# A change to a kernel

A Trainium2 kernel in Tile for eight cores. Each change is traced through the code before it is run; then its result is given, and at the end why.

## The inputs

From the reference program:

~~~python
D_MODEL = 1024
BATCH = 1
SEQ = 1024
DEPTH = 1
HEAD_DIM = 64
NSA_HEADS = 8
NSA_KV_HEADS = 2
NSA_GROUP = NSA_HEADS // NSA_KV_HEADS
CMP_BLOCK = 32
CMP_STRIDE = 16
CMP_HIDDEN = 256
SLC_BLOCK = 64
N_SELECT = 16
WINDOW = 512
NSA_Q_BLOCK = 64
N_BRANCH = 3
CONV_CHANNELS = 256
CONV_WIDTH = 31
GLA_HEADS = 4
GLA_KEY_DIM = 128
GLA_VALUE_DIM = 256
GLA_GATE_RANK = 16
GLA_TAU = 16.0
GLA_CHUNK = 64
REL_BUCKETS = 32
REL_MAX_DIST = 128
D_FF = -(-8 * D_MODEL // (3 * 256)) * 256
PLE_DIM = 256
EPS = 1e-6
NEG = -1e30
BIG = 1e30
D_MIX = NSA_HEADS * HEAD_DIM + CONV_CHANNELS + GLA_VALUE_DIM
IN_SPLITS = (
    NSA_HEADS * HEAD_DIM,
    NSA_KV_HEADS * HEAD_DIM, NSA_KV_HEADS * HEAD_DIM,
    NSA_KV_HEADS * HEAD_DIM, NSA_KV_HEADS * HEAD_DIM,
    NSA_KV_HEADS * HEAD_DIM, NSA_KV_HEADS * HEAD_DIM,
    NSA_HEADS * N_BRANCH,
    2 * CONV_CHANNELS,
    GLA_KEY_DIM, GLA_KEY_DIM, GLA_VALUE_DIM,
    GLA_GATE_RANK,
    GLA_VALUE_DIM,
)
D_IN = sum(IN_SPLITS)
~~~

The reference program's inputs, by name, type and shape, before any split over the cores:

~~~text
x: bfloat16 [1, 1024, 1024]
p: bfloat16 [1, 1, 1024, 256]
rel_bias: bfloat16 [32, 8]
mix_norm_g: bfloat16 [1, 1024]
w_in: bfloat16 [1, 1024, 2600]
w_out: bfloat16 [1, 1024, 1024]
cmp_pos_k: bfloat16 [1, 32, 64]
cmp_w1_k: bfloat16 [1, 2048, 256]
cmp_b1_k: bfloat16 [1, 256]
cmp_w2_k: bfloat16 [1, 256, 64]
cmp_pos_v: bfloat16 [1, 32, 64]
cmp_w1_v: bfloat16 [1, 2048, 256]
cmp_b1_v: bfloat16 [1, 256]
cmp_w2_v: bfloat16 [1, 256, 64]
conv_w: bfloat16 [1, 31, 256]
conv_b: bfloat16 [1, 256]
conv_ln_g: bfloat16 [1, 256]
conv_ln_b: bfloat16 [1, 256]
gla_w_alpha: bfloat16 [1, 16, 128]
gla_b_alpha: bfloat16 [1, 128]
gla_norm_g: bfloat16 [1, 256]
ffn_norm_g: bfloat16 [1, 1024]
ffn_w_gate: bfloat16 [1, 1024, 2816]
ffn_w_up: bfloat16 [1, 1024, 2816]
ffn_w_down: bfloat16 [1, 2816, 1024]
ple_norm_g: bfloat16 [1, 1024]
ple_w_gate: bfloat16 [1, 1024, 1024]
ple_w_proj: bfloat16 [1, 256, 1024]
final_norm_g: bfloat16 [1024]
~~~

## The kernel

This version passes the check below. Lines that stand in the diff are not repeated here, as marked.

~~~python
import math
import numpy as np
import ml_dtypes
import concourse.bass as bass
import concourse.tile as tile
from concourse import mybir
BF = mybir.dt.bfloat16
F32 = mybir.dt.float32
ACT = mybir.ActivationFunctionType
OP = mybir.AluOpType
AX = mybir.AxisListType
ALL8 = ("core_a", "core_b", "hbm")
GROUPS = [list(range(8))]
EPS = 1e-6
NEG = -1e30
from contextlib import ExitStack
NW = 10
NL = 5
def input_shard_spec():
    return {
        "x": (None, ALL8, None),
        "p": (None, None, ALL8, None),
        "rel_bias": (None, ALL8),
        "cmp_w1_k": (None, None, ALL8),
        "cmp_w1_v": (None, None, ALL8),
        "cmp_b1_k": (None, ALL8),
        "cmp_b1_v": (None, ALL8),
    }
def _bucket(d):
    n = np.maximum(d, 0)
    nf = np.maximum(n, 1).astype(np.float32)
    large = 16 + (np.log(nf / np.float32(16)) / np.float32(math.log(8.0)) * np.float32(16)).astype(np.int32)
    return np.where(n < 16, n, np.minimum(large, 31))
def _consts():
    bf = ml_dtypes.bfloat16
    i = np.arange(128)
    ident = (i[:, None] == i[None, :]).astype(np.float32)
    j128 = (i[:, None] + i[None, :] == 127).astype(np.float32)
    j63 = (i[:, None] + i[None, :] == 62).astype(np.float32)
    wk = np.where(i[None, :] >= i[:, None], NEG, 0.0)
    wq = np.where(i[:, None] >= i[None, :], NEG, 0.0)
    same = (i[:, None] // 64) == (i[None, :] // 64)
    tri = (same & (i[:, None] <= i[None, :])).astype(np.float32)
    cb = np.concatenate([ident, j128, j63, wk, wq, tri], axis=1).astype(bf)
    lo = (same & (i[:, None] > i[None, :])).astype(np.float32)
    cf = np.concatenate([tri / 16.0, lo / 16.0], axis=1).astype(np.float32)
    d = np.arange(2048) - 1023
    b = _bucket(d)
    oh = np.zeros((33, 2048), np.float32)
    oh[b, np.arange(2048)] += 1.0
    oh[31, :] -= 1.0
    oh[:, d < 0] = 0.0
    oh[32, d < 0] = NEG
    ind = np.zeros((3, 2, 1024), np.float32)
    ind[0, 0] = 1.0
    ind[1, 1] = 1.0
    ind[2, 0, 0:63] = 1.0
    return cb, cf, oh.astype(bf), ind.astype(bf)
def kernel(tc, ins, outs):
    nc = tc.nc
    V, S, P, T, Y = nc.vector, nc.scalar, nc.gpsimd, nc.tensor, nc.sync
    cb_np, cf_np, oh_np, ind_np = _consts()
    cb_d = nc.inline_tensor(cb_np, name="c_bf")
    cf_d = nc.inline_tensor(cf_np, name="c_f32")
    oh_d = nc.inline_tensor(oh_np, name="c_oh")
    ind_d = nc.inline_tensor(ind_np, name="c_ind")
    w3 = ins["w_in"][0].rearrange("(k p) c -> p k c", p=128)
    out = outs[0]
    vtab = nc.dram_tensor("vtab", [2048], BF)
    es = ExitStack()
    es.enter_context(tc.manual_schedule())
    main = es.enter_context(tc.tile_pool(name="main", bufs=1))
    wk = es.enter_context(tc.tile_pool(name="wk", bufs=2))
    wts = es.enter_context(tc.tile_pool(name="wts", bufs=1))
# ... lines 75 to 84 stand in the diff
        t = wts.tile(shape, BF, tag="w", bufs=NW, name=name)
        Y.dma_start(out=t[:], in_=src)
        return t
    def colsrc(nm, c0, n):
# ... lines 89 to 94 stand in the diff
    WK, WQ, TRI = cb[:, 384:512], cb[:, 512:640], cb[:, 640:768]
    ident = cb[:, 0:128]
    def bcast(eng, nm, n, src):
# ... lines 98 to 106 stand in the diff
    C2 = wload(w3[:, :, 0:512], [128, 8, 512], "C2")
    vecs = main.tile([128, 128], BF, name="vecs")
    V.memset(vecs[:], 0.0)
    P.dma_start(out=vecs[64:126, :], in_=ins["conv_w"][0].rearrange("l (h c) -> (l h) c", h=2))
    P.dma_start(out=vecs[32:64, 0:64], in_=ins["cmp_pos_k"][0])
# ... lines 112 to 129 stand in the diff
        Y.dma_start(out=scr[gates_n[0]:gates_n[0] + 1, 0:ap.shape[-1]], in_=ap)
        gates_n[0] += 1
    mhalf = main.tile([128, 8], F32, name="mhalf")
    V.memset(mhalf[:], -0.5)
    pidv = V.partition_id()
    def rstd_of(sumsq, n, scale, w=1):
        t = wk.tile([128, w], F32, tag="rs%d" % w, bufs=4, name="rs")
        V.tensor_scalar(t[:], sumsq, scale, EPS, OP.mult, OP.add)
        r = wk.tile([128, w], F32, tag="rr%d" % w, bufs=4, name="rr")
        P.tensor_tensor(r[:], t[:], mhalf[:, 0:w], OP.pow)
        return r
    KV = at_.tile([128, 2, 8, 128], BF, name="KV")
    QK = at_.tile([128, 3, 8, 128], BF, name="QK")
    Vsw = at_.tile([128, 8, 134], BF, name="Vsw")
    HR = at_.tile([64, 8, 64], BF, name="HR")
    GA = at_.tile([128, 8, 130], F32, name="GA")
    HH = at_.tile([128, 9, 2, 32], BF, name="HH")
    RN = main.tile([128, 8, 64], BF, name="RN")
    V.memset(QK[64:128], 0.0)
    V.memset(QK[64:65, 1, :, :], 1.0)
# ... lines 150 to 155 stand in the diff
    col_cm = tc.collective(
        replica_groups=GROUPS, sems=7,
        shared_outs=[KV[:], QK[0:64], Vsw[:], HR[:], GA[:], HH[:, 1:9], RN[:]])
    col = col_cm.__enter__()
    sems = list(col.sems)
    def xch(k, o, i, acquire, **kw):
        inc = col.remote_dma_broadcast_einops(o, i, remote_sem=sems[k], **kw)
        col.wait_inc(sems[k], inc, acquire=[acquire])
    hn = wk.tile([128, 1024], BF, tag="hn", bufs=2, name="hn")
    junk = wk.tile([128, 1024], BF, tag="junk", bufs=1, name="junk")
    ss = wk.tile([128, 1], F32, tag="ss", bufs=4, name="ss")
# ... lines 167 to 174 stand in the diff
        V.tensor_tensor(o[:, 0:5, :], p_[:, 0:640].rearrange("p (a b) -> p a b", a=5),
                        gcols[:, 0:5].unsqueeze(2).to_broadcast([128, 5, 128]), OP.mult)
        for k in range(5, 8):
            S.activation(o[:, k, :], p_[:, k * 128:(k + 1) * 128], ACT.Copy, scale=gcols[:, k:k + 1])
        return o
    pt = bank(BF, name="pt_vecA")
    T.transpose(pt[:, 0:128], vecA[:], ident)
    colA = main.tile([128, 8], F32, name="colA")
    V.tensor_copy(colA[:], pt[:, 0:8])
    xT = transp(hn, colA[:], "xT")
    pt = bank(BF, name="pt_vec")
    T.transpose(pt[:, 0:128], vecs[:], ident)
    cols = main.tile([128, 128], F32, name="cols")
    V.tensor_copy(cols[:], pt[:, 0:128])
    posT = main.tile([128, 32], BF, name="posT")
    V.tensor_copy(posT[:], cols[:, 32:64])
    C3 = wts.tile([128, 8, 512], BF, tag="w", bufs=NW, name="C3")
# ... lines 192 to 207 stand in the diff
        for h in range(2):
            mm(pv[0:1, h * 512:h * 512 + 512], rel[:], oh[:, c * 1024 + h * 512:c * 1024 + h * 512 + 512], True, True)
        if c == 0:
            S.copy(vrow[:, c * 1024:(c + 1) * 1024], pv[0:1, :])
        else:
            V.tensor_copy(vrow[:, c * 1024:(c + 1) * 1024], pv[0:1, :])
    S.dma_start(out=vtab[:].rearrange("(a b) -> a b", a=1), in_=vrow[:])
    HT = at_.tile([128, 256], BF, name="HT")
    HC = at_.tile([128, 1024], BF, name="HC")
    vt = vtab[:]
    V.memset(HC[:], 0.0)
    Y.dma_start(out=HT[:], in_=bass.AP(tensor=vt.tensor, offset=896, ap=[[1, 128], [1, 256]]))
    Y.dma_start(out=HC[0:63, :], in_=bass.AP(tensor=vt.tensor, offset=0, ap=[[16, 63], [1, 1024]]))
    cf = main.tile([128, 256], F32, name="cf")
    P.dma_start(out=cf[:], in_=cf_d[:, :])
    walpha = main.tile([16, 128], BF, name="walpha")
    P.dma_start(out=walpha[:], in_=ins["gla_w_alpha"][0])
    balpha = bcast(P, "balpha", 128, ins["gla_b_alpha"][0:1, :])
    W2 = at_.tile([64, 8, 2, 64], BF, name="W2")
    V.memset(W2[0:32, :, 1, :], 0.0)
# ... lines 228 to 234 stand in the diff
    def proj(o, w, c0):
        for k in range(8):
            mm(o, w[:, k, c0:c0 + o.shape[0]], xT[:, k, :], k == 0, k == 7)
    pk = bank(name="pkv")
    proj(pk[:, 0:128], C0, 0)
    proj(pk[:, 128:256], C0, 128)
    pkv = pk[:, 0:256].rearrange("p (a b) -> p a b", a=2)
    V.tensor_copy(skv[0:64, 0, :], pkv[0:64, 0, :])
    S.copy(skv[64:128, 1, :], pkv[64:128, 1, :])
# ... lines 244 to 250 stand in the diff
        src = pk[g * 64:g * 64 + 64, 0:256].rearrange("p (a b) -> p a b", a=2).unsqueeze(1).to_broadcast([64, 4, 2, 128])
        if g == 0:
# ... lines 253 to 259 stand in the diff
        mm(pv[:, 128:280], xT[:, k, :], C1[:, k, 256:408], k == 0, k == 7)
    eg = wk.tile([128, 24], F32, tag="eg", name="eg")
    S.activation(eg[:], pv[:, 256:280], ACT.Tanh, scale=0.5)
    for g in range(2):
        src = pv[:, 0:256].rearrange("p (t g d) -> p t g d", t=2, g=2)[:, :, g, :].unsqueeze(1).to_broadcast([128, 4, 2, 64])
        dst = sv[:, g * 4:g * 4 + 4, 0:130].rearrange("p s (t d) -> p s t d", t=2)[:, :, :, 0:64]
        if g == 0:
            S.copy(dst, src)
# ... lines 268 to 274 stand in the diff
    S.activation(sqk[:, 0:8:2, 0, :], pq3[0:64], ACT.Copy, scale=0.125)
# ... lines 276 to 296 stand in the diff
    fg, fu, fd, wpg = [None] * 6, [None] * 6, [None] * 6, [None] * 2
    def ldg(c, ld=wload):
        n = 512 if c < 5 else 256
        fg[c] = ld(colsrc("ffn_w_gate", c * 512, n), [128, 8, n], "fg%d" % c)
    def ldu(c, ld=wload):
        n = 512 if c < 5 else 256
        fu[c] = ld(colsrc("ffn_w_up", c * 512, n), [128, 8, n], "fu%d" % c)
    def ldd(c, ld=wload):
        n = 4 if c < 5 else 2
        fd[c] = ld(ins["ffn_w_down"][0].rearrange("(k p) c -> p k c", p=128)[:, c * 4:c * 4 + n, :], [128, n, 1024], "fd%d" % c)
    pb = bank(name="pbias")
    for l in range(32):
        mm(pb[0:64, 0:1], WB[:, l, :], posT[:, l:l + 1], l == 0, l == 31)
    hb = main.tile([64, 1], F32, name="hb")
    V.tensor_tensor(hb[:], pb[0:64, 0:1], cols[0:64, 0:1], OP.add)
# ... lines 312 to 318 stand in the diff
    hx = wk.tile([64, 2, 63], F32, tag="hx", name="hx")
    V.tensor_scalar(hx[:], phv, hb[:], 0.5, OP.add, OP.mult)
    he = wk.tile([64, 2, 63], F32, tag="he", name="he")
    S.activation(he[:], hx[:], ACT.Tanh)
    for g in range(2):
# ... lines 324 to 394 stand in the diff
            mm(pgr[:, 0:256], xT[:, k, :], C4[:, k, 16:272], k == 0, k == 7)
# ... lines 396 to 402 stand in the diff
        Sx = at_.tile([128, 17, 64], F32, name="Sx")
        V.memset(Sx[:, 0, :], 0.0)
        for n in range(15):
# ... lines 406 to 424 stand in the diff
        for h in range(4):
            mm(po[:, h * 64:h * 64 + 64], aT[:, h, :], gv[:, h * 64:h * 64 + 64], False, h == 3, True)
        o2 = wk.tile([128, 256], F32, tag="o2", bufs=1, name="o2")
        S.copy(o2[:], po[:, 0:256])
        osq = wk.tile([128, 256], F32, tag="osq", bufs=1, name="osq")
        V.tensor_tensor(osq[:], o2[:], o2[:], OP.mult)
        oss = main.tile([128, 4], F32, name="oss")
        V.tensor_reduce(oss[:], osq[:].rearrange("p (a b) -> p a b", a=4), AX.X, OP.add)
        orr = rstd_of(oss[:], 4, 1.0 / 64, w=4)
        V.tensor_tensor(osq[:], o2[:], grg[:], OP.mult)
        V.tensor_tensor(ygl.rearrange("p (a b) -> p a b", a=4), osq[:].rearrange("p (a b) -> p a b", a=4),
                        orr[:].unsqueeze(2).to_broadcast([128, 4, 64]), OP.mult)
    hT = main.tile([128, 2, 160], BF, name="hTc")
    def conv1():
        pc = bank(name="pconv")
        for b in range(4):
            proj(pc[:, b * 128:(b + 1) * 128], C5, b * 128)
        e = wk.tile([128, 256], F32, tag="ge", name="ce")
        S.activation(e[:], pc[:, 256:512], ACT.Tanh, scale=0.5)
# ... lines 444 to 449 stand in the diff
        ldu(0)
        ldd(0)
        ldg(1)
        ldu(1)
    def conv2():
        V.tensor_copy(hT[:, :, 0:32], HH[:, bass.ds(pidv, 1), :, :].rearrange("p o h t -> p (o h) t"))
        pcv = bank(name="pcv")
        for h2 in range(2):
            for l in range(31):
                mm(pcv[:, h2 * 128:(h2 + 1) * 128], hT[:, h2, 2 + l:130 + l], DG[h2][:, l, :], l == 0, l == 30)
        ldd(1)
        ldg(2)
        cy = main.tile([128, 256], F32, name="cy")
        V.tensor_tensor(cy[:], pcv[:, 0:256], cvb[:], OP.add)
        bst = main.tile([128, 6], F32, name="bst")
        V.bn_stats(bst[:], cy[:])
        mv = main.tile([128, 2], F32, name="mv")
        V.bn_aggr(mv[:], bst[:])
        cr = rstd_of(mv[:, 1:2], 1, 1.0)
        G["cv"] = (cy, mv, cr)
# ... lines 470 to 494 stand in the diff
            mm(pk[0:64, 0:63], W2[:, r, 0, :], HR[:, r, 0:63], r == 0, r == 7)
        for r in range(8):
            mm(pk[0:63, 64:128], HR[:, r, 0:63], W2[:, r, 1, :], r == 0, r == 7)
        V.tensor_copy(kca[0:64, 0:63], pk[0:64, 0:63])
        S.copy(Vc[0:63, 0:64], pk[0:63, 64:128])
    def cmp_max():
        pc = bank(name="pc1")
        for i in range(8):
# ... lines 503 to 580 stand in the diff
        V.tensor_scalar(dn[:], pair[:, :, :, 64:65].rearrange("p a b c -> p a (b c)"), 1e-30, None, OP.max)
        V.reciprocal(dn[:], dn[:])
        V.tensor_tensor(dn[:], dn[:], gate[:, i0:i0 + 2, :], OP.mult)
        t0 = at_.tile([128, 2, 3, 64], F32, tag="t0", bufs=2, name="t0")
        V.tensor_tensor(t0[:], pair[:, :, :, 0:64], dn[:].unsqueeze(3).to_broadcast([128, 2, 3, 64]), OP.mult)
        t1 = at_.tile([128, 2, 64], F32, tag="t1", bufs=2, name="t1")
        V.tensor_tensor(t1[:], t0[:, :, 0, :], t0[:, :, 1, :], OP.add)
        V.tensor_tensor(sn[:, i0:i0 + 2, :], t1[:], t0[:, :, 2, :], OP.add)
    def ple_proj():
        ptp = bank(BF, n=1024, name="ptp")
        for k in range(2):
            T.transpose(ptp[:, k * 128:(k + 1) * 128], pown[:, k * 128:(k + 1) * 128], ident)
        pT_ = wk.tile([128, 256], BF, tag="pT_", bufs=1, name="pT_")
        V.tensor_copy(pT_[:], ptp[:, 0:256])
        for c in range(2):
            pb2 = bank(name="ppp")
            for k in range(2):
                mm(pb2[:], pT_[:, k * 128:(k + 1) * 128], wpp[0][:, k, c * 512:(c + 1) * 512], k == 0, k == 1)
            S.activation(pph[:, c * 512:(c + 1) * 512], pb2[:], ACT.Copy, scale=0.5)
    pph = main.tile([128, 1024], BF, name="pph")
    yT = main.tile([128, 8, 128], BF, name="yT")
    x1p = wk.tile([128, 1024], F32, tag="xf", bufs=3, name="x1p")
    def wout_a():
        pty = bank(BF, n=1024, name="pty")
        for k in range(4):
            T.transpose(pty[:, k * 128:(k + 1) * 128], ysm[:, k * 128:(k + 1) * 128], ident)
        V.tensor_copy(yT[:, 4:8, :], pty[:, 0:512].rearrange("p (a b) -> p a b", a=4))
        for c in range(2):
            px = bank(name="pxa")
# ... lines 610 to 636 stand in the diff
    at_cm.__exit__(None, None, None)
    late = es.enter_context(tc.tile_pool(name="late", bufs=1, reuse_waits="tile"))
    def lload(src, shape, name):
        t = late.tile(shape, BF, tag="l", bufs=NL, name=name)
        Y.dma_start(out=t[:], in_=src)
        return t
    gate_on(RN[0:1, 7, :])
    ldu(2, lload)
    ldd(2, lload)
    ldg(3, lload)
    ldu(3, lload)
    ldd(3, lload)
    ldg(4)
    ldu(4)
    ldd(4)
    ldg(5)
    ldu(5)
    ldd(5)
# ... lines 655 to 661 stand in the diff
    V.tensor_copy(yT[:, 0:4, :], pty[:, 0:512].rearrange("p (a b) -> p a b", a=4))
    px = big("px1")
    for c in range(2):
        for k in range(4):
            mm(px[:, c * 512:(c + 1) * 512], yT[:, k, :], wo[c][:, k, :], k == 0, k == 3)
    x1 = wk.tile([128, 1024], F32, tag="xf", bufs=3, name="x1")
    V.tensor_tensor(x1[:], px[:], x1p[:], OP.add)
    def norm(xin, name, scale=True):
        junk = wk.tile([128, 1024], BF, tag="junk", bufs=1, name="junk2")
        ss = wk.tile([128, 1], F32, tag="ss", bufs=4, name="ss2")
        S.activation(junk[:], xin[:], ACT.Square, accum_out=ss[:])
        r = rstd_of(ss[:], 1, 1.0 / 1024)
        o = wk.tile([128, 1024], BF, tag="hn", bufs=2, name=name)
        if not scale:
            return o, r
        V.tensor_scalar(o[:], xin[:], r[:], None, OP.mult)
# ... lines 678 to 684 stand in the diff
        for wt, o in ((fg[c], 0), (fu[c], 512)):
            for f in range(nb):
                for k in range(8):
                    mm(pgu[:, o + f * 128:o + (f + 1) * 128], wt[:, k, f * 128:(f + 1) * 128], h1T[:, k, :], k == 0, k == 7)
        sg = wk.tile([128, 512], BF, tag="sg", bufs=2, name="sg")
        S.activation(sg[:, 0:nb * 128], pgu[:, 0:nb * 128], ACT.Silu)
        at = wk.tile([128, 512], BF, tag="at", bufs=2, name="at")
        V.tensor_tensor(at[:, 0:nb * 128], pgu[:, 512:512 + nb * 128], sg[:, 0:nb * 128], OP.mult)
        return at
    def down(c, at):
        nb = 4 if c < 5 else 2
# ... lines 696 to 702 stand in the diff
        down(c - 1, at)
        at = at2
# ... lines 705 to 711 stand in the diff
    for c in range(2):
        for k in range(8):
            mm(pgt[:, c * 512:(c + 1) * 512], h2T[:, k, :], wpg[c][:, k, :], k == 0, k == 7)
    th = wk.tile([128, 1024], F32, tag="xf", bufs=3, name="th")
    S.activation(th[:], pgt[:], ACT.Tanh, scale=0.5)
    x3 = wk.tile([128, 1024], F32, tag="xf", bufs=3, name="x3")
    V.scalar_tensor_tensor(th[:], th[:], 1.0, pph[:], OP.add, OP.mult)
    V.tensor_tensor(x3[:], th[:], x2[:], OP.add)
    fin, fr = norm(x3, "fin", False)
    ov = out[0].rearrange("(r p) f -> p r f", r=8)
    for c in range(2):
        sl = slice(c * 512, c * 512 + 512)
        V.scalar_tensor_tensor(fin[:, sl], x3[:, sl], fr[:], fing[:, sl], OP.mult, OP.mult)
        inc = col.remote_dma_broadcast_einops(evr[c][:], fin[:, sl], remote_sem=sems[c], repeat="R p f -> S p R f")
        col.wait_inc(sems[c], inc, acquire=[evr[c][:]])
    for c in range(2):
        Y.dma_start(out=ov[:, :, c * 512:c * 512 + 512], in_=evr[c][:])
    es.close()
~~~

## The check

Each version is built for the chip and then run in the instruction-level simulator with its race detector on. The run must end, and the outputs must be finite and agree with the reference within bounds. A version can fail by a data race, a semaphore race, a deadlock, NaN or inf, wrong values, a read of memory that it has not written, or a refusal by the build. The simulator fills memory that was never written with NaN and refuses most reads of bytes that still belong to an earlier tile. Tile gives a tile its slot at its first write; tiles of one tag take their slots in the order in which the code first writes them, while other ready work may be reordered; a deadlock over slots is found when the kernel is built. The race detector takes semaphore waits and drains, with what follows from them, as order. Queue order serves between TensorE's matmuls and transposes, except in the row-tile case below; on another engine it does not order a compute instruction's write after an earlier compute instruction's read, whatever the distance. It also counts as data races, when nothing orders them, two engines on one PSUM bank and 32-partition quadrant, reads included; two matmuls from different row tiles of one tiling mode into one bank and quadrant; and two Pool instructions in which different Q7 cores both read or both write the same 16 partitions, the cores being counted from each operand's start partition. A wait on an engine's compute instruction covers its earlier compute instructions. Most reads of SBUF or PSUM bytes last written under another tensor's name are refused, padding included.

## Change 1, to the kernel above

~~~diff
--- before.py
+++ after.py
@@ -75,10 +75,10 @@
     ps = es.enter_context(tc.tile_pool(name="ps", bufs=2, space=bass.MemoryType.PSUM))
     at_cm = tc.tile_pool(name="attn", bufs=1)
     at_ = at_cm.__enter__()
-    def bank(dt=F32, n=512, name=None):
-        return ps.tile([128, n], dt, tag="bk", bufs=2, name=name or "pst")
+    def bank(dt=F32, n=512, name=None, tag="bk"):
+        return ps.tile([128, n], dt, tag=tag, bufs=2 if tag == "p2" else 1, name=name or "pst")
     def big(name):
-        return ps.tile([128, 1024], F32, tag="bb", bufs=3, name=name)
+        return ps.tile([128, 1024], F32, tag="bb", bufs=2, name=name)
     def mm(o, l, r, st, sp, skip=False):
         T.matmul(o, l, r, start=st, stop=sp, skip_group_check=skip)
     def wload(src, shape, name):
@@ -89,6 +89,9 @@
         return ins[nm][0].rearrange("(k p) c -> p k c", p=128)[:, :, c0:c0 + n]
     xown = main.tile([128, 1024], BF, name="xown")
     Y.dma_start(out=xown[:], in_=ins["x"][0])
+    vecA = main.tile([128, 128], BF, name="vecA")
+    V.memset(vecA[:], 0.0)
+    S.dma_start(out=vecA[0:8, :], in_=ins["mix_norm_g"][0].rearrange("(a b) -> a b", b=128))
     cb = main.tile([128, 768], BF, name="cb")
     S.dma_start(out=cb[:], in_=cb_d[:, :])
     ident, J128, J63 = cb[:, 0:128], cb[:, 128:256], cb[:, 256:384]
@@ -98,9 +101,6 @@
         t = main.tile([128, n], BF, name="bc_" + nm)
         eng.dma_start(out=t[:], in_=src.to_broadcast([128, n]))
         return t
-    vecA = main.tile([128, 128], BF, name="vecA")
-    V.memset(vecA[:], 0.0)
-    S.dma_start(out=vecA[0:8, :], in_=ins["mix_norm_g"][0].rearrange("(a b) -> a b", b=128))
     sqk = wts.tile([64, 8, 3, 128], BF, tag="w", bufs=NW, name="sqk")
     C0 = wload(w3[:, :, 512:896], [128, 8, 384], "C0")
     C1 = wload(w3[:, :, 896:1304], [128, 8, 408], "C1")
@@ -112,18 +112,6 @@
     P.dma_start(out=vecs[32:64, 64:128], in_=ins["cmp_pos_v"][0])
     P.dma_start(out=vecs[0:1, 0:32], in_=ins["cmp_b1_k"][0:1, :])
     P.dma_start(out=vecs[0:1, 32:64], in_=ins["cmp_b1_v"][0:1, :])
-    P.dma_start(out=vecs[8:16, :], in_=ins["ffn_norm_g"][0].rearrange("(a b) -> a b", b=128))
-    P.dma_start(out=vecs[16:24, :], in_=ins["ple_norm_g"][0].rearrange("(a b) -> a b", b=128))
-    rel = main.tile([33, 1], BF, name="rel")
-    V.memset(rel[:], 1.0)
-    P.dma_start(out=rel[0:32, :], in_=ins["rel_bias"][:, :])
-    oh = wk.tile([33, 2048], BF, tag="xf", bufs=3, name="oh")
-    P.dma_start(out=oh[:], in_=oh_d[:, :])
-    WB = at_.tile([128, 32, 64], BF, name="WB")
-    V.memset(WB[0:64, :, 32:64], 0.0)
-    V.memset(WB[64:128, :, 0:32], 0.0)
-    P.dma_start(out=WB[0:64, :, 0:32], in_=ins["cmp_w1_k"][0].rearrange("(l d) h -> d l h", d=64))
-    P.dma_start(out=WB[64:128, :, 32:64], in_=ins["cmp_w1_v"][0].rearrange("(l d) h -> d l h", d=64))
     scr = nc.dram_tensor("scr", [8, 64], BF)
     gates_n = [0]
     def gate_on(ap):
@@ -150,6 +138,21 @@
     V.memset(QK[64:66, 2, :, :], 1.0)
     V.memset(QK[64:65, 2, :, :], 0.0)
     V.memset(HH[:, 0, :, :], 0.0)
+    Z = at_.tile([128, 8, 128], BF, name="Z")
+    Zc = at_.tile([128, 2, 128], BF, name="Zc")
+    Vc = at_.tile([128, 65], BF, name="Vc")
+    zero = at_.tile([128, 390], BF, name="zero")
+    gvz = at_.tile([128, 2, 256], BF, name="gvz")
+    qtz = at_.tile([128, 4, 128], BF, name="qtz")
+    Sz = at_.tile([128, 2, 256], BF, name="Sz")
+    V.memset(Z[:], 0.0)
+    V.memset(Zc[:], 0.0)
+    V.memset(Vc[:], 0.0)
+    V.memset(Vc[0:63, 64:65], 1.0)
+    V.memset(zero[:], 0.0)
+    V.memset(gvz[:], 0.0)
+    V.memset(qtz[:], 0.0)
+    V.memset(Sz[:], 0.0)
     kca = at_.tile([128, 128], BF, name="kca")
     V.memset(kca[:], 0.0)
     V.memset(kca[96:97, 0:63], 1.0)
@@ -167,8 +170,20 @@
     S.activation(junk[:], xown[:], ACT.Square, accum_out=ss[:])
     r0 = rstd_of(ss[:], 1, 1.0 / 1024)
     V.tensor_scalar(hn[:], xown[:], r0[:], None, OP.mult)
+    P.dma_start(out=vecs[8:16, :], in_=ins["ffn_norm_g"][0].rearrange("(a b) -> a b", b=128))
+    P.dma_start(out=vecs[16:24, :], in_=ins["ple_norm_g"][0].rearrange("(a b) -> a b", b=128))
+    rel = main.tile([33, 1], BF, name="rel")
+    V.memset(rel[:], 1.0)
+    P.dma_start(out=rel[0:32, :], in_=ins["rel_bias"][:, :])
+    oh = wk.tile([33, 2048], BF, tag="xf", bufs=3, name="oh")
+    P.dma_start(out=oh[:], in_=oh_d[:, :])
+    WB = at_.tile([128, 32, 64], BF, name="WB")
+    V.memset(WB[0:64, :, 32:64], 0.0)
+    V.memset(WB[64:128, :, 0:32], 0.0)
+    P.dma_start(out=WB[0:64, :, 0:32], in_=ins["cmp_w1_k"][0].rearrange("(l d) h -> d l h", d=64))
+    P.dma_start(out=WB[64:128, :, 32:64], in_=ins["cmp_w1_v"][0].rearrange("(l d) h -> d l h", d=64))
     def transp(h, gcols, name):
-        p_ = bank(BF, n=1024, name="pt_" + name)
+        p_ = bank(BF, n=1024, name="pt_" + name, tag="p2")
         for k in range(8):
             T.transpose(p_[:, k * 128:(k + 1) * 128], h[:, k * 128:(k + 1) * 128], ident)
         o = wk.tile([128, 8, 128], BF, tag="hT", bufs=2, name=name)
@@ -192,16 +207,10 @@
     C4 = wts.tile([128, 8, 272], BF, tag="w", bufs=NW, name="C4")
     C5 = wts.tile([128, 8, 512], BF, tag="w", bufs=NW, name="C5")
     DG = [wts.tile([128, 31, 128], BF, tag="w", bufs=NW, name="DG%d" % c) for c in range(2)]
-    identh = main.tile([128, 128], BF, name="identh")
-    V.tensor_scalar(identh[:], ident, 0.5, None, OP.mult)
-    identh = identh[:]
     def build_dg(a, b):
         for t in range(a, b):
             c = cols[:, 64 + (t % 31) * 2 + t // 31:65 + (t % 31) * 2 + t // 31]
-            if t < 36:
-                V.tensor_scalar(DG[t // 31][:, t % 31, :], ident, c, 0.5, OP.mult, OP.mult)
-            else:
-                S.activation(DG[t // 31][:, t % 31, :], identh, ACT.Copy, scale=c)
+            P.tensor_scalar(DG[t // 31][:, t % 31, :], ident, c, 0.5, OP.mult, OP.mult)
     vrow = wk.tile([1, 2048], BF, tag="xf", bufs=3, name="vrow")
     for c in range(2):
         pv = big("pv")
@@ -228,7 +237,6 @@
     V.memset(W2[32:64, :, 0, :], 0.0)
     P.dma_start(out=W2[0:32, :, 0, :], in_=ins["cmp_w2_k"][0].rearrange("(r j) d -> j r d", j=32))
     P.dma_start(out=W2[32:64, :, 1, :], in_=ins["cmp_w2_v"][0].rearrange("(r j) d -> j r d", j=32))
-    build_dg(0, 62)
     skv = at_.tile([128, 2, 128], BF, name="skv")
     sv = at_.tile([128, 8, 134], BF, name="sv")
     V.memset(sv[:], 1.0)
@@ -244,7 +252,7 @@
     V.tensor_copy(skv[0:64, 1, :], pkv[64:128, 0, :])
     S.copy(skv[64:128, 0, :], pkv[0:64, 1, :])
     xch(0, KV[:], skv[:], KV[:], repeat="R p g t -> S p g R t")
-    pk = bank(name="pksw")
+    pk = bank(name="pksw", tag="p2")
     proj(pk[:, 0:128], C0, 256)
     proj(pk[:, 128:256], C1, 128)
     for g in range(2):
@@ -253,7 +261,7 @@
             S.copy(sqk[:, 0:4, 1:3, :], src)
         else:
             V.tensor_copy(sqk[:, 4:8, 1:3, :], src)
-    pv = bank(name="pvsw")
+    pv = bank(name="pvsw", tag="p2")
     for k in range(8):
         mm(pv[:, 0:128], xT[:, k, :], C1[:, k, 0:128], k == 0, k == 7)
     for k in range(8):
@@ -268,7 +276,7 @@
         else:
             V.tensor_copy(dst, src)
     V.tensor_scalar(sv[:, :, 130:133], eg[:].rearrange("p (a b) -> p a b", a=8), 0.5, 0.5, OP.mult, OP.add)
-    pq = bank(name="pq")
+    pq = bank(name="pq", tag="po")
     for b in range(4):
         proj(pq[:, b * 128:(b + 1) * 128], C2, b * 128)
     pq3 = pq[:].rearrange("p (a b) -> p a b", a=4)
@@ -276,21 +284,14 @@
     V.tensor_scalar(sqk[:, 1:8:2, 0, :], pq3[64:128], 0.125, None, OP.mult)
     xch(1, QK[0:64], sqk[:], QK[0:64], rearrange="R p S b t -> S p b R t")
     xch(2, Vsw[:], sv[:], Vsw[:], rearrange="R p S f -> S p R f")
+    build_dg(0, 6)
     gate_on(sqk[0:1, 7, 0, 0:64])
     Y.dma_start(out=C3[:], in_=w3[:, :, 1816:2328])
     Y.dma_start(out=C4[:], in_=w3[:, :, 2328:2600])
-    glag = bcast(P, "glag", 256, ins["gla_norm_g"][0:1, :])
-    lng = bcast(P, "lng", 256, ins["conv_ln_g"][0:1, :])
-    lnb = bcast(P, "lnb", 256, ins["conv_ln_b"][0:1, :])
-    cvb = bcast(P, "cvb", 256, ins["conv_b"][0:1, :])
-    for t in (glag, lng, lnb):
-        V.tensor_scalar(t[:], t[:], 0.5, None, OP.mult)
     wo = [None, None]
     def ldo(c):
         wo[c] = wload(colsrc("w_out", c * 512, 512), [128, 8, 512], "wout%d" % c)
     pown = main.tile([128, 256], BF, name="pown")
-    P.dma_start(out=pown[:], in_=ins["p"][0, 0])
-    fing = bcast(P, "fing", 1024, ins["final_norm_g"].rearrange("(a b) -> a b", a=1))
     wpp = [None]
     def ldp():
         wpp[0] = wload(ins["ple_w_proj"][0].rearrange("(k p) c -> p k c", p=128), [128, 2, 1024], "wpp")
@@ -312,7 +313,7 @@
     shd = at_.tile([64, 8, 64], BF, name="shd")
     V.memset(shd[:], 0.0)
     KVf = KV[:].rearrange("p g a b -> p g (a b)")
-    ph = bank(name="phid")
+    ph = bank(name="phid", tag="p2")
     phv = ph[0:64, 0:126].rearrange("p (g n) -> p g n", g=2)
     for l in range(32):
         mm(phv, WB[:, l, :], KVf[:, :, l:l + 993:16], l == 0, l == 31)
@@ -324,71 +325,78 @@
         V.scalar_tensor_tensor(shd[:, g * 4:g * 4 + 4, 0:63], he[:, g, :].unsqueeze(1).to_broadcast([64, 4, 63]), 1.0,
                                hx[:, g, :].unsqueeze(1).to_broadcast([64, 4, 63]), OP.add, OP.mult)
     xch(3, HR[:], shd[:], HR[:], rearrange="R p S f -> S p R f")
+    build_dg(6, 30)
+    glag = bcast(P, "glag", 256, ins["gla_norm_g"][0:1, :])
+    lng = bcast(P, "lng", 256, ins["conv_ln_g"][0:1, :])
+    lnb = bcast(P, "lnb", 256, ins["conv_ln_b"][0:1, :])
+    cvb = bcast(P, "cvb", 256, ins["conv_b"][0:1, :])
+    P.dma_start(out=pown[:], in_=ins["p"][0, 0])
+    fing = bcast(P, "fing", 1024, ins["final_norm_g"].rearrange("(a b) -> a b", a=1))
     gate_on(shd[0:1, 7, :])
     Y.dma_start(out=C5[:], in_=w3[:, :, 1304:1816])
     ldo(0)
     ldo(1)
-    def gla1():
+    G = {}
+    gqk = at_.tile([128, 256], F32, name="gqk")
+    gv = at_.tile([128, 256], BF, name="gv")
+    gkt = at_.tile([128, 128], F32, name="gkt")
+    la = at_.tile([128, 128], F32, name="la")
+    eb = at_.tile([128, 128], F32, name="eb")
+    enb = at_.tile([128, 128], F32, name="enb")
+    ekd = at_.tile([128, 128], F32, name="ekd")
+    kd = at_.tile([128, 128], BF, name="kd")
+    qt = at_.tile([128, 128], BF, name="qt")
+    kt = at_.tile([128, 128], BF, name="kt")
+    sg_ = at_.tile([128, 130], F32, name="sgla")
+    gaT = at_.tile([16, 128], BF, name="gaT")
+    def gla1a():
         pga = bank(name="pga")
         proj(pga[0:16, 0:128], C4, 0)
-        gaT = wk.tile([16, 128], BF, tag="gaT", bufs=1, name="gaT")
-        V.tensor_copy(gaT[:], pga[0:16, 0:128])
+        S.copy(gaT[:], pga[0:16, 0:128])
+    def gla1b():
         pfm = bank(name="pfm")
         proj(pfm[:, 0:128], C3, 0)
         proj(pfm[:, 128:256], C3, 128)
         mm(pfm[:, 256:384], gaT[:], walpha[:], True, True)
-        gqk = at_.tile([128, 256], F32, name="gqk")
+        xa = at_.tile([128, 128], F32, name="xa")
+        V.tensor_tensor(xa[:], pfm[:, 256:384], balpha[:], OP.add)
         S.copy(gqk[:], pfm[:, 0:256])
-        xa = wk.tile([128, 128], F32, tag="xa", bufs=1, name="xa")
-        V.tensor_tensor(xa[:], pfm[:, 256:384], balpha[:], OP.add)
-        ab = wk.tile([128, 128], F32, tag="ab", bufs=1, name="ab")
+        ab = at_.tile([128, 128], F32, name="ab")
         V.scalar_tensor_tensor(ab[:], xa[:], -1.0, xa[:], OP.mult, OP.min)
         S.activation(ab[:], ab[:], ACT.Exp)
         S.activation(ab[:], ab[:], ACT.Ln, bias=1.0)
-        la = wk.tile([128, 128], F32, tag="la", bufs=1, name="la")
         V.scalar_tensor_tensor(la[:], xa[:], 0.0, ab[:], OP.min, OP.subtract)
+    def gla1c():
         ptk = bank(name="ptk")
         for k in range(8):
             mm(ptk[:, 0:384], xT[:, k, :], C3[:, k, 128:512], k == 0, k == 7)
-        gv = at_.tile([128, 256], BF, name="gv")
         S.copy(gv[:], ptk[:, 128:384])
-        gvz = at_.tile([128, 2, 256], BF, name="gvz")
-        P.memset(gvz[:], 0.0)
-        V.tensor_copy(gvz[0:64, 0, :], ptk[0:64, 128:384])
-        V.tensor_copy(gvz[64:128, 1, :], ptk[64:128, 128:384])
-        gkt = wk.tile([128, 128], F32, tag="gkt", bufs=1, name="gkt")
         S.copy(gkt[:], ptk[:, 0:128])
+        V.tensor_copy(gvz[0:64, 0, :], gv[0:64, :])
+        V.tensor_copy(gvz[64:128, 1, :], gv[64:128, :])
+    def gla1d():
         pcu = bank(name="pcu")
         mm(pcu[:, 0:128], la[:], cf[:, 0:128], True, True)
         mm(pcu[:, 128:256], cf[:, 128:256], la[:], True, True)
-        eb = at_.tile([128, 128], F32, name="eb")
-        enb = wk.tile([128, 128], F32, tag="enb", bufs=1, name="enb")
-        ekd = wk.tile([128, 128], F32, tag="ekd", bufs=1, name="ekd")
         S.activation(ekd[:], pcu[:, 128:256], ACT.Exp)
         S.activation(eb[:], pcu[:, 0:128], ACT.Exp)
         S.activation(enb[:], pcu[:, 0:128], ACT.Exp, scale=-1.0)
-        kd = at_.tile([128, 128], BF, name="kd")
         V.tensor_tensor(kd[:], gkt[:], ekd[:], OP.mult)
+    def gla1e():
         pU = bank(name="pU")
         mm(pU[:], kd[:], gvz[:].rearrange("p a b -> p (a b)"), True, True)
-        sg_ = at_.tile([128, 130], F32, name="sgla")
         pUv = pU[:].rearrange("p (c f) -> p c f", c=2)
         for h in range(4):
             r = slice(h * 32, h * 32 + 32)
-            V.tensor_copy(sg_[r, 0:128].rearrange("p (c f) -> p c f", c=2), pUv[r, :, h * 64:h * 64 + 64])
+            S.copy(sg_[r, 0:128].rearrange("p (c f) -> p c f", c=2), pUv[r, :, h * 64:h * 64 + 64])
         V.tensor_copy(sg_[:, 128:130], eb[:, 63:128:64])
         xch(4, GA[:], sg_[:], GA[:], repeat="R p f -> S p R f")
-        qt = at_.tile([128, 128], BF, name="qt")
-        kt = at_.tile([128, 128], BF, name="kt")
+        build_dg(46, 62)
         V.scalar_tensor_tensor(qt[:], gqk[:, 0:128], 32.0 ** -0.5, eb[:], OP.mult, OP.mult)
         V.tensor_tensor(kt[:], gqk[:, 128:256], enb[:], OP.mult)
-        qtz = at_.tile([128, 4, 128], BF, name="qtz")
-        P.memset(qtz[:], 0.0)
         for h in range(4):
             V.tensor_copy(qtz[h * 32:h * 32 + 32, h, :], qt[h * 32:h * 32 + 32, :])
-        return gv, qt, kt, qtz
     grg = main.tile([128, 256], F32, name="grg")
-    G = {}
     def gla_gate():
         pgr = bank(name="pgr")
         for k in range(8):
@@ -396,7 +404,7 @@
         e = wk.tile([128, 256], F32, tag="ge", name="ge")
         S.activation(e[:], pgr[:, 0:256], ACT.Tanh, scale=0.5)
         V.scalar_tensor_tensor(e[:], e[:], 1.0, pgr[:, 0:256], OP.add, OP.mult)
-        V.tensor_tensor(grg[:], e[:], glag[:], OP.mult)
+        V.scalar_tensor_tensor(grg[:], e[:], 0.5, glag[:], OP.mult, OP.mult)
     ysm = main.tile([128, 512], BF, name="ysm")
     ycv, ygl = ysm[:, 0:256], ysm[:, 256:512]
     def gla_scan():
@@ -406,19 +414,15 @@
             c = n % 2
             V.scalar_tensor_tensor(Sx[:, n + 1, :], Sx[:, n, :], GA[:, n // 2, 128 + c:129 + c],
                                    GA[:, n // 2, c * 64:c * 64 + 64], OP.mult, OP.add)
-        Sz = at_.tile([128, 2, 256], BF, name="Sz")
-        V.memset(Sz[:], 0.0)
         for h in range(4):
             r = slice(h * 32, h * 32 + 32)
             V.tensor_copy(Sz[r, :, h * 64:h * 64 + 64], Sx[r, bass.ds(pidv * 2, 2), :])
-        G["Sz"] = Sz
-    def gla2():
-        gv, qt, kt, qtz = G["t"]
-        Sz = G["Sz"]
+    aT = at_.tile([128, 4, 128], BF, name="aT")
+    def gla2a():
         pa = bank(name="pa")
         mm(pa[:], kt[:], qtz[:].rearrange("p a b -> p (a b)"), True, True)
-        aT = at_.tile([128, 4, 128], BF, name="aT")
         V.tensor_tensor(aT[:], pa[:].rearrange("p (a b) -> p a b", a=4), TRI.unsqueeze(1).to_broadcast([128, 4, 128]), OP.mult)
+    def gla2b():
         po = bank(name="pogla")
         for c in range(2):
             mm(po[c * 64:c * 64 + 64, 0:256], qt[:, c * 64:c * 64 + 64], Sz[:, c, :], True, False, True)
@@ -444,6 +448,7 @@
         V.scalar_tensor_tensor(hT[:, :, 32:160], e[:].rearrange("p (a b) -> p a b", a=2), 1.0,
                                pc[:, 0:256].rearrange("p (a b) -> p a b", a=2), OP.add, OP.mult)
         xch(5, HH[:, 1:9], hT[:, :, 128:160], HH[:, 1:9], repeat="R p h t -> S p R h t")
+        build_dg(30, 46)
         gate_on(hT[0:1, 1, 128:160])
         ldp()
         ldg(0)
@@ -470,25 +475,15 @@
     def conv3():
         cy, mv, cr = G["cv"]
         V.tensor_scalar(cy[:], cy[:], mv[:, 0:1], cr[:], OP.subtract, OP.mult)
-        V.tensor_tensor(cy[:], cy[:], lng[:], OP.mult)
-        V.tensor_tensor(cy[:], cy[:], lnb[:], OP.add)
+        V.scalar_tensor_tensor(cy[:], cy[:], 0.5, lng[:], OP.mult, OP.mult)
+        V.scalar_tensor_tensor(cy[:], lnb[:], 0.5, cy[:], OP.mult, OP.add)
         e2 = wk.tile([128, 256], F32, tag="ge", name="ge2")
         S.activation(e2[:], cy[:], ACT.Tanh)
         V.scalar_tensor_tensor(ycv, e2[:], 1.0, cy[:], OP.add, OP.mult)
     gate = Vsw[:, :, 130:133]
-    Z = at_.tile([128, 9, 128], BF, name="Z")
-    Zc = at_.tile([128, 8, 128], BF, name="Zc")
-    P.memset(Z[:], 0.0)
-    P.memset(Zc[:], 0.0)
-    Vc = at_.tile([128, 65], BF, name="Vc")
-    V.memset(Vc[:], 0.0)
-    V.memset(Vc[0:63, 64:65], 1.0)
-    zero = at_.tile([128, 390], BF, name="zero")
-    V.memset(zero[:], 0.0)
     sn = main.tile([128, 8, 64], BF, name="sn")
     Q = [QK[:, b, :, :].rearrange("p a b -> p (a b)") for b in range(3)]
     qa, KA = Q[0], (None, Q[1], Q[2])
-    ec = at_.tile([128, 1024], BF, name="ec")
     def cmp_kv():
         pk = bank(name="pkc")
         for r in range(8):
@@ -503,78 +498,74 @@
             o = pc[:, i * 64:i * 64 + 63]
             mm(o, qa[:, i * 128:(i + 1) * 128], kca[:, 0:63], True, False, True)
             mm(o, HC[:, i * 128:(i + 1) * 128], J63[:, 0:63], False, True, True)
-        V.tensor_reduce(Zc[:, :, 96:97], pc[:].rearrange("p (a b) -> p a b", a=8)[:, :, 0:63], AX.X, OP.max, negate=True)
-        V.tensor_scalar(Zc[:, 0, 96:97], Zc[:, 0, 96:97], 1e20, None, OP.min)
-    def cmp_exp():
-        pz = big("pzc")
-        for i in range(8):
-            mm(pz[:, i * 128:(i + 1) * 128], Zc[:, i, :], ident, True, True, True)
-        V.tensor_copy(qa[96:97, :], pz[96:97, :])
-        pt2 = big("pt2")
-        for h in range(2):
-            mm(pt2[:, h * 512:h * 512 + 512], kca[:], qa[:, h * 512:h * 512 + 512], True, False)
-            mm(pt2[:, h * 512:h * 512 + 512], J63, HC[:, h * 512:h * 512 + 512], False, True)
-        S.activation(ec[:], pt2[:], ACT.Exp)
-    def pass1(i):
+        pcv_ = pc[:].rearrange("p (a b) -> p a b", a=8)
+        V.tensor_reduce(Z[:, 0:6, 96:97], pcv_[:, 0:6, 0:63], AX.X, OP.max, negate=True)
+        V.tensor_reduce(Zc[:, :, 96:97], pcv_[:, 6:8, 0:63], AX.X, OP.max, negate=True)
+        V.tensor_scalar(Z[:, 0, 96:97], Z[:, 0, 96:97], 1e20, None, OP.min)
+    def cmp_row():
+        pz = bank(name="pzc")
+        for a in range(2):
+            mm(pz[:, a * 128:a * 128 + 128], Zc[:, a, :], ident, True, True, True)
+        V.tensor_copy(qa[96:97, 768:1024], pz[96:97, 0:256])
+    def pass1(i, br):
         qi = qa[:, i * 128:(i + 1) * 128]
-        for br in (1, 2):
-            ka = KA[br]
-            j0 = 0 if br == 1 else max(0, i - 4)
-            n = (i + 1 - j0) * 128
-            pq = big("pq")
-            for b0 in range(0, n, 512):
-                b1 = min(n, b0 + 512)
-                adds = []
-                for j in range(j0, i + 1):
-                    o = (j - j0) * 128
-                    if b0 <= o < b1:
-                        if j == i:
-                            adds.append((o, HT[:, 0:128], J128))
-                        elif j == i - 1:
-                            adds.append((o, HT[:, 128:256], J128))
-                        elif br == 2 and j == i - 4:
-                            adds.append((o, ident, WQ))
-                mm(pq[:, b0:b1], qi, ka[:, j0 * 128 + b0:j0 * 128 + b1], True, not adds, True)
-                for t, (o, l, r) in enumerate(adds):
-                    mm(pq[:, o:o + 128], l, r, False, t == len(adds) - 1, True)
-            V.tensor_reduce(Z[:, i, 63 + br:64 + br], pq[:, 0:n], AX.X, OP.max, negate=True)
+        ka = KA[br]
+        j0 = 0 if br == 1 else max(0, i - 4)
+        n = (i + 1 - j0) * 128
+        pq = big("pq")
+        for b0 in range(0, n, 512):
+            b1 = min(n, b0 + 512)
+            adds = []
+            for j in range(j0, i + 1):
+                o = (j - j0) * 128
+                if b0 <= o < b1:
+                    if j == i:
+                        adds.append((o, HT[:, 0:128], J128))
+                    elif j == i - 1:
+                        adds.append((o, HT[:, 128:256], J128))
+                    elif br == 2 and j == i - 4:
+                        adds.append((o, ident, WQ))
+            mm(pq[:, b0:b1], qi, ka[:, j0 * 128 + b0:j0 * 128 + b1], True, not adds, True)
+            for t, (o, l, r) in enumerate(adds):
+                mm(pq[:, o:o + 128], l, r, False, t == len(adds) - 1, True)
+        V.tensor_reduce(Z[:, i, 63 + br:64 + br], pq[:, 0:n], AX.X, OP.max, negate=True)
     opair = [None]
     def maxrow(i):
         pz = bank(name="pz")
         mm(pz[:, 0:128], Z[:, i, :], ident, True, True)
-        V.tensor_copy(qa[64:66, i * 128:(i + 1) * 128], pz[64:66, 0:128])
-    def pass2(i, first):
+        hi = 66 if i > 5 else 97
+        V.tensor_copy(qa[64:hi, i * 128:(i + 1) * 128], pz[64:hi, 0:128])
+    def blocks(i):
+        bl = [(1, j) for j in range(i + 1)] + [(2, j) for j in range(max(0, i - 4), i + 1)]
+        return bl + [(0, 0)]
+    def chunk(i, bl, ex, c):
         qi = qa[:, i * 128:(i + 1) * 128]
-        exs = []
-        for br in (1, 2):
-            ka = KA[br]
-            j0 = 0 if br == 1 else max(0, i - 4)
-            nj = i + 1 - j0
-            pT = big("pT")
-            for j in range(j0, i + 1):
-                o = pT[:, (j - j0) * 128:(j - j0 + 1) * 128]
-                add = None
+        part = bl[c * 4:c * 4 + 4]
+        pT = bank(name="pT", tag="p2")
+        for t, (br, j) in enumerate(part):
+            o = pT[:, t * 128:(t + 1) * 128]
+            add = None
+            if br == 0:
+                add = (J63, HC[:, i * 128:(i + 1) * 128])
+                mm(o, kca[:], qi, True, False, True)
+            else:
                 if j == i:
                     add = (J128, HT[:, 0:128])
                 elif j == i - 1:
                     add = (J128, HT[:, 128:256])
                 elif br == 2 and j == i - 4:
                     add = (ident, WK)
-                mm(o, ka[:, j * 128:(j + 1) * 128], qi, True, add is None, True)
-                if add:
-                    mm(o, add[0], add[1], False, True, True)
-            ex = at_.tile([128, 1024], BF, tag="ex", bufs=3, name="ex")
-            S.activation(ex[:, 0:nj * 128], pT[:, 0:nj * 128], ACT.Exp)
-            exs.append((ex, j0))
-        return exs
-    def pv(i, exs, a):
-        po = opair[0][:, a * 195:a * 195 + 195]
-        mm(po[:, 0:65], ec[:, i * 128:(i + 1) * 128], Vc[:], False, False, True)
-        for br in (1, 2):
-            ex, j0 = exs[br - 1]
-            for j in range(j0, i + 1):
-                mm(po[:, br * 65:br * 65 + 65], ex[:, (j - j0) * 128:(j - j0 + 1) * 128],
-                   Vsw[:, j, (br - 1) * 65:br * 65], False, br == 2 and j == i, True)
+                mm(o, KA[br][:, j * 128:(j + 1) * 128], qi, True, add is None, True)
+            if add:
+                mm(o, add[0], add[1], False, True, True)
+        n = len(part) * 128
+        S.activation(ex[:, c * 512:c * 512 + n], pT[:, 0:n], ACT.Exp)
+    def pvc(i, bl, ex, c):
+        po = opair[0][:, (i % 2) * 195:(i % 2) * 195 + 195]
+        for t in range(c * 4, min(len(bl), c * 4 + 4)):
+            br, j = bl[t]
+            rhs = Vc[:] if br == 0 else Vsw[:, j, (br - 1) * 65:br * 65]
+            mm(po[:, br * 65:br * 65 + 65], ex[:, t * 128:(t + 1) * 128], rhs, False, br == 0, True)
     def combine(i0):
         pair = opair[0][:, 0:390].rearrange("p (a b c) -> p a b c", a=2, b=3)
         dn = wk.tile([128, 2, 3], F32, tag="dn", name="dn")
@@ -610,27 +601,47 @@
             for k in range(4, 8):
                 mm(px[:], yT[:, k, :], wo[c][:, k, :], k == 4, k == 7)
             V.tensor_tensor(x1p[:, c * 512:(c + 1) * 512], px[:], xown[:, c * 512:(c + 1) * 512], OP.add)
-    order = [7, 6, 5, 4, 3, 2, 1, 0]
-    pass1(7)
-    cmp_kv()
-    cmp_max()
-    G["t"] = gla1()
-    cmp_exp()
+    fills = {
+        (7, 0): [gla1a], (7, 1): [cmp_kv], (7, 2): [cmp_max], (7, 3): [cmp_row],
+        (6, 0): [gla1b], (6, 1): [gla1c], (6, 2): [gla1d], (6, 3): [conv1],
+        (5, 0): [gla1e], (5, 1): [gla_gate], (5, 2): [gla2a],
+        (4, 0): [conv2], (4, 1): [gla_scan], (4, 2): [conv3],
+        (3, 0): [gla2b], (3, 1): [ple_proj],
+        (2, 0): [wout_a],
+    }
+    pass1(7, 1)
+    pass1(7, 2)
+    for f in fills[(7, 0)]:
+        f()
     maxrow(7)
-    fills = {0: [gla_gate, conv1], 1: [], 2: [gla_scan], 3: [conv2], 4: [gla2], 5: [conv3], 6: [ple_proj], 7: [wout_a]}
-    for n, i in enumerate(order):
-        if n + 1 < 8:
-            pass1(order[n + 1])
-        exs = pass2(i, n == 0)
-        for f in fills.get(n, []):
-            f()
-        if n % 2 == 0:
-            opair[0] = bank(name="po")
-            mm(opair[0][:, 0:390], ident, zero[:], True, False, True)
-        if n + 1 < 8:
-            maxrow(order[n + 1])
-        pv(i, exs, i % 2)
-        if n % 2 == 1:
+    pend = []
+    for i in range(7, -1, -1):
+        bl = blocks(i)
+        ex = at_.tile([128, 14 * 128], BF, tag="ex", bufs=2, name="ex")
+        nch = (len(bl) + 3) // 4
+        for c in range(max(nch, 2)):
+            if c < nch:
+                if c == nch - 1 and i == 7:
+                    for f in fills[(7, 3)]:
+                        f()
+                chunk(i, bl, ex, c)
+            if c < 2 and i > 0:
+                pass1(i - 1, c + 1)
+            for f in fills.get((i, c), []):
+                if not (i == 7 and c in (0, 3)):
+                    f()
+            if c == 0 and i % 2 == 1:
+                if pend:
+                    pend.pop()()
+                opair[0] = bank(name="po", tag="po")
+                mm(opair[0][:, 0:390], ident, zero[:], True, False, True)
+            if c > 0 and c - 1 < nch:
+                pvc(i, bl, ex, c - 1)
+        if i > 0:
+            maxrow(i - 1)
+        for c in range(max(nch, 2) - 1, nch):
+            pvc(i, bl, ex, c)
+        if i % 2 == 0:
             combine(i)
     xch(6, RN[:], sn[:], RN[:], rearrange="R p S f -> S p R f")
     col_cm.__exit__(None, None, None)
@@ -655,7 +666,7 @@
     for c in range(2):
         wpg[c] = wload(colsrc("ple_w_gate", c * 512, 512), [128, 8, 512], "wpg%d" % c)
     evr = [wts.tile([128, 8, 512], BF, tag="w", bufs=NW, name="evr%d" % c) for c in range(2)]
-    pty = bank(BF, n=1024, name="pty2")
+    pty = bank(BF, n=1024, name="pty2", tag="p2")
     RNf = RN[:].rearrange("p a b -> p (a b)")
     for k in range(4):
         T.transpose(pty[:, k * 128:(k + 1) * 128], RNf[:, k * 128:(k + 1) * 128], ident)
@@ -678,7 +689,7 @@
         return o
     h1 = norm(x1, "h1")
     h1T = transp(h1, cols[:, 8:16], "h1T")
-    pd = big("pdown")
+    pd = [bank(name="pd0", tag="po"), bank(name="pd1", tag="bk")]
     def gateup(c):
         nb = 4 if c < 5 else 2
         pgu = big("pgu")
@@ -696,7 +707,7 @@
         for f in range(nb):
             kk = c * 4 + f
             for hf in range(2):
-                mm(pd[:, hf * 512:(hf + 1) * 512], at[:, f * 128:(f + 1) * 128], fd[c][:, f, hf * 512:(hf + 1) * 512], kk == 0, kk == 21)
+                mm(pd[hf][:], at[:, f * 128:(f + 1) * 128], fd[c][:, f, hf * 512:(hf + 1) * 512], kk == 0, kk == 21)
     at = gateup(0)
     for c in range(1, 7):
         at2 = gateup(c) if c < 6 else None
@@ -705,7 +716,8 @@
     col = es.enter_context(tc.collective(replica_groups=GROUPS, sems=2, shared_outs=[evr[0][:], evr[1][:]]))
     sems = list(col.sems)
     x2 = wk.tile([128, 1024], F32, tag="xf", bufs=3, name="x2")
-    V.tensor_tensor(x2[:], pd[:], x1[:], OP.add)
+    for hf in range(2):
+        V.tensor_tensor(x2[:, hf * 512:hf * 512 + 512], pd[hf][:], x1[:, hf * 512:hf * 512 + 512], OP.add)
     h2 = norm(x2, "h2")
     h2T = transp(h2, cols[:, 16:24], "h2T")
     pgt = big("pgt")
~~~

### Trace

1. The diff, in order.
 - PSUM: `bank` takes a tag. "bk" and "po" get 1 buffer, "p2" gets 2, and `big` goes from 3 to 2.
 - `vecA` moves ahead of `cb`. The loads of `vecs` rows 8-23, `rel`, `oh` and `WB` move behind `hn`.
 - `Z` (8 rows), `Zc` (2 rows), `Vc`, `zero`, `gvz`, `qtz`, `Sz` are allocated early, with Vector memsets.
 - `transp`, `pksw`, `pvsw`, `phid`, `pty2` use "p2"; `pq` uses "po".
 - `identh` goes; `build_dg` runs on Pool in four pieces.
 - `glag`, `lng`, `lnb`, `cvb`, `pown`, `fing` load later; the 0.5 factors move into their uses.
 - GLA is split into `gla1a`..`gla1e`, `gla2a`, `gla2b`, with temporaries in `at_`.
 - `ec` goes. Compressed scores become block `(0, 0)` in 512-wide chunks; `cmp_row` and `maxrow` write row 96.
 - A new loop with `fills`; `pd` becomes two banks.

2. PSUM space. "bk" takes 1 bank, "p2" 2, "bb" 2 x 2 = 4 and "po" 1, so 8 in all. The Trainium skill's PSUM page gives 8 banks of 2 KiB; a BF tile of 1024 is exactly 2 KiB. It fits with none spare.

3. Does any single-buffer tag hold a tile while the code needs another? On "po": `pq`, the `po` tiles at i = 7, 5, 3, 1, then `pd0`. `combine(i)` at even i comes before the next `bank(name="po", tag="po")` at c == 0 of odd i. On "bk", each fill evacuates its bank before opening another (`pcu` to `ekd`, `eb`, `enb`; then `pU`), and `wout_a` copies `pty` before `px`. `pd1` is held through the FFN, where `gateup` uses `big` and `transp` uses "p2". No cycle.

4. Tag "w", 10 slots, order of first writes. Now: C0, C1, C2, sqk, DG0 (in `build_dg(0, 6)`), C3, C4, C5, wo0, wo1; that is ten. DG1 is the eleventh, first written at t = 31 inside `build_dg(30, 46)`. Then come wpp, fg0, fu0, fd0, fg1, fu1 in `conv1`. C0, C1, C2 and sqk are finished by then and serve DG1, wpp, fg0, fu0. C3 was last read in `gla1c` at (6, 1), before `conv1` at (6, 3), and serves fd0; C5 serves fg1. For fu1 there remain C4, DG0, DG1 and the `wo` tiles. C4 is read by `gla_gate` at (5, 1), later in the code.

5. Is that a deadlock? The fu1 load waits on the Sync queue until `gla_gate` has read C4. Its inputs are `xT`, C4 and `glag`, and `glag` comes by a Pool DMA. The compute in front of it (i = 6 chunks, `gla1e`, `pass1`) reads `QK`, `HT`, `HC`, `gv`, `kd`, none loaded by Sync behind fu1. `conv2` then frees DG0 and DG1 for fd1 and fg2. Does the builder accept a write placed before its slot's last readers? The tail already does so: `ldu(4)` through the `wpg` loads are written or queued before `wo` and `fg[0]` are read. The stated rule also lets ready work on the other engines proceed. The suspicion closes.

6. Is all of DG built? The ranges 0-6, 6-30, 30-46 and 46-62 cover 62 taps. The last is in `gla1e` at (5, 0); `conv2` at (4, 0) reads later. `P.tensor_scalar` takes `ident`, an F32 `[128, 1]` scalar from `cols` and 0.5, all in SBUF, so the ban on PSUM for Pool is met. Every operand starts at partition 0, so each Q7 core stays on its own 16 partitions, as in `rstd_of`.

7. The loop counts. Block counts for i = 7..0 are 14, 13, 12, 11, 9, 7, 5, 3, so `nch` is 4, 4, 3, 3, 3, 2, 2, 1. For i = 7, `pvc` runs for c = 0, 1, 2 inside and 3 after. For i = 4 it runs 0, 1 and then 2. For i = 0, c = 1 has no chunk, `pvc` takes 0, and `range(1, 1)` is empty. Every block is used once, and every key of `fills` is reached: (6, 3) needs nch 4, (5, 2) and (4, 2) need 3. `(7, 0)` runs before the loop; `(7, 3)` runs before the last chunk.

8. Row 96 of `qa`. `cmp_max` at (7, 2) needs it zero, because `kca[96:97, 0:63]` is 1. `QK[64:128]` was zeroed. The only `maxrow` so far is 7 with hi = 66, and `kca` rows 64-65 keep the zero memset in the printed lines. `cmp_row` then fills columns 768:1024 for i = 6, 7 from `Zc`, before chunk 3, which holds `(0, 0)` of i = 7. For i <= 5, `maxrow` copies 64:97. Z column 96 was filled by `cmp_max`, columns 66-95 are zero, and `maxrow(5)` comes at the end of i = 6. `KA` row 96 is zero, so the finite values do not leak into the other branches.

9. Rows 64 and 65. `pass1(i - 1, 1)` and `pass1(i - 1, 2)` run at c = 0 and 1, before `maxrow(i - 1)`, so the maxima are taken with these rows at zero. `chunk` of i - 1 comes after. That order holds down to i = 1.

10. `has_written` bits. In `chunk` each 128-column region does its start matmul and its add before the next start. The Trainium skill's PSUM page says a start clears the bits of the whole bank, not the data, so finished regions survive. In the `po` bank only the zero matmul has start, over 390 columns; every `pvc` matmul adds. `cmp_row` and `pcu` use disjoint columns of completed single matmuls.

11. Unwritten bytes. `ex` has 14 x 128 columns; `pvc` reads only columns that `chunk` exponentiated. `gvz`, `qtz`, `Sz` and `Vc` are zeroed before their partial writes. `vecs` rows 8-23 arrive before `pt_vec` in the code, so Tile tracks them. `oh`, `rel` and `WB` still precede their readers.

12. Values. `grg` is e x 0.5 x glag. `conv3` forms cy x 0.5 x lng, then lnb x 0.5 + cy, the old formula. `gvz` comes from bf16 `gv`, the same rounding. `aT`, `kd` and `sg_` are unchanged. `pd[hf]` takes the same column halves, and both are added to `x1`.

13. Exchanges. `xch(5)` now precedes `xch(4)`; each uses its own `sems[k]` with one increment and wait, and every core has the same order. `HH` and `GA` are read at (4, 0) and (4, 1), after both.

14. Space. In `at_`, 256 + 3072 bytes arrive from `wk` and `ex` adds 1024, while Z, Zc and `ec` give back 3840. The net is a gain of 512 there and a loss of 3328 in `wk`; `identh` gives back 256 more.

15. Weighing. No fault was followed to a failure. The riskiest new access is the fu1 load, whose slot waits for C4; `mm(pgr[:, 0:256], xT[:, k, :], C4[:, k, 16:272], k == 0, k == 7)` frees it with no need of the Sync queue. The forecast is a pass, with residual risk in that slot order.

Verdict before the run: it passes the check (chance of passing: 77 in 100).

### Result

The version passed the check.

## Why change 1 passed

A near version read memory that it had not written, or went out of bounds:

~~~text
concourse.bass_interp.WorkerFailure: Worker process crashed during simulation: 4 (exit code 1), 6 (exit code 1)
Worker 4 raised RuntimeError: Attempt to read data for sbuf tensor DG0_217 (id: 45) accessed memory that's uninitialized
(The other workers' errors are in this exception's `raised`, and on stderr.)
~~~

From that version to this one:

~~~diff
--- before.py
+++ after.py
@@ -326,4 +326,5 @@
                                hx[:, g, :].unsqueeze(1).to_broadcast([64, 4, 63]), OP.add, OP.mult)
     xch(3, HR[:], shd[:], HR[:], rearrange="R p S f -> S p R f")
+    build_dg(6, 30)
     glag = bcast(P, "glag", 256, ins["gla_norm_g"][0:1, :])
     lng = bcast(P, "lng", 256, ins["conv_ln_g"][0:1, :])
@@ -391,5 +392,5 @@
         V.tensor_copy(sg_[:, 128:130], eb[:, 63:128:64])
         xch(4, GA[:], sg_[:], GA[:], repeat="R p f -> S p R f")
-        build_dg(50, 62)
+        build_dg(46, 62)
         V.scalar_tensor_tensor(qt[:], gqk[:, 0:128], 32.0 ** -0.5, eb[:], OP.mult, OP.mult)
         V.tensor_tensor(kt[:], gqk[:, 128:256], enb[:], OP.mult)
@@ -448,4 +449,5 @@
                                pc[:, 0:256].rearrange("p (a b) -> p a b", a=2), OP.add, OP.mult)
         xch(5, HH[:, 1:9], hT[:, :, 128:160], HH[:, 1:9], repeat="R p h t -> S p R h t")
+        build_dg(30, 46)
         gate_on(hT[0:1, 1, 128:160])
         ldp()
~~~

The place most easily broken is the coverage of the tap tables. `DG` has two tiles of 31 taps, allocated by `wts.tile([128, 31, 128], ...)`, and `conv2` reads every one through `DG[h2][:, l, :]` for `l in range(31)`. The old single `build_dg(0, 62)` is replaced by four calls on Pool: `build_dg(0, 6)`, `build_dg(6, 30)`, `build_dg(30, 46)` and `build_dg(46, 62)`. They meet without a gap, and all are traced before `conv2` at (4, 0): the third in `conv1` at (6, 3), the last in `gla1e` at (5, 0).

The near version's differing lines leave out `build_dg(6, 30)` and `build_dg(30, 46)` and start the last piece at 50. With `build_dg(0, 6)` unchanged, taps 6 to 49 are never written: taps 6 to 30 of `DG0` and, since t // 31 picks the tile, taps 0 to 18 of `DG1`. `conv2` reads `DG[0]` first, and the message names `DG0_217` as accessed while uninitialized; the reading matmul is likely the one at l = 6. The deciding rule, that in most reads of SBUF or PSUM every byte read must first be written under that tensor's name, comes from the check's text and the message; the ranges come from the code.

On a chip. No chip run of this version is shown, and a pass in the simulator leaves that open.

The trace in hindsight. Step 6 decided it: "The ranges 0-6, 6-30, 30-46 and 46-62 cover 62 taps" is right (6 + 24 + 16 + 16), and it is the coverage the near version lost. Step 14 holds, with "256 + 3072 bytes arrive from `wk`". The single-buffer `wk` temporaries moved are `gaT` 256 and `xa`, `ab`, `la`, `gkt`, `enb`, `ekd`, six of 512 bytes, so 3328 leave `wk` as said, and `at_` changes by 3328 + 1024 - (256 + 1536 + 2048 = 3840) = 512, which agrees, so no number fails. Step 5 leaned on the builder accepting the slot order of "w"; the pass settles that it builds.

To carry over. When one building loop over a table is split into ranges issued at several places, check that the ranges cover every index the reader uses and that all are issued before that reader.
